# A change to a kernel

A Trainium2 kernel in raw Bass for eight cores. Each change is traced through the code before it is run; then its result is given, and at the end why.

## The reference

~~~python
import jax, jax.numpy as jnp
from jax import lax
import numpy as np
D_MODEL = 1024
BATCH = 8
SEQ = 2048
DEPTH = 1
CHUNK = 64
N_META = 16
Q_BLOCK = 128
N_HEADS_A = 8
HEAD_DIM_A = 64
ATTN_WIDTH = N_HEADS_A * HEAD_DIM_A
KV_LATENT = 128
IDX_HEADS = 8
IDX_DIM = 32
TOPK_MAX = 256
ATTN_SCALE = HEAD_DIM_A ** -0.5
IDX_SCALE = (IDX_HEADS ** -0.5) * (IDX_DIM ** -0.5)
POOL_WINDOWS = (2, 4, 8, 16)
POOL_WIDTH = 512
POOL_GROUP = POOL_WIDTH // len(POOL_WINDOWS)
IN_SIZES = (ATTN_WIDTH, KV_LATENT, IDX_HEADS * IDX_DIM, IDX_DIM, IDX_HEADS, POOL_WIDTH, 2 * D_MODEL)
IN_WIDTH = sum(IN_SIZES)
N_GROUPS = 4
EXPERTS_PER_GROUP = 8
TOP_E = 2
EXPERT_HIDDEN = 256
EPS = 1e-6
kernel_name = 'hybrid_dsa_pool_hmoe_stream_block'
def _rmsnorm(x, g):
    xf = x.astype(jnp.float32)
    y = xf * lax.rsqrt(jnp.mean(xf * xf, axis=-1, keepdims=True) + EPS)
    return (y * g.astype(jnp.float32)).astype(x.dtype)
def _chunk_ids(n):
    p = jnp.arange(n, dtype=jnp.int32)
    return jnp.where(p < N_META, 0, 1 + (p - N_META) // CHUNK)
def _sparse_attention(q_abs, iq, iw, c, ik, w_uv, k_top):
    B, T, _ = c.shape
    nb = -(-T // Q_BLOCK)
    pad = nb * Q_BLOCK - T
    key_chunk = _chunk_ids(T)
    q_chunk = _chunk_ids(nb * Q_BLOCK).reshape(nb, Q_BLOCK)
    def to_blocks(a):
        a = jnp.pad(a, [(0, 0), (0, pad)] + [(0, 0)] * (a.ndim - 2))
        return jnp.moveaxis(a.reshape((B, nb, Q_BLOCK) + a.shape[2:]), 1, 0)
    def block(args):
        qa, qi, qw, qc = args
        admissible = key_chunk[None, :] <= qc[:, None]
        rel = jax.nn.relu(jnp.einsum('bqhd,bsd->bqhs', qi, ik))
        score = jnp.einsum('bqhs,bqh->bqs', rel, qw)
        score = jnp.where(admissible[None], score, -jnp.inf)
        _, sel = lax.top_k(score, k_top)
        valid = key_chunk[sel] <= qc[None, :, None]
        c_sel = jax.vmap(lambda cb, ib: cb[ib])(c, sel)
        logits = jnp.einsum('bqhc,bqkc->bqhk', qa, c_sel).astype(jnp.float32) * ATTN_SCALE
        logits = jnp.where(valid[:, :, None, :], logits, -jnp.inf)
        p = jax.nn.softmax(logits, axis=-1).astype(c.dtype)
        o_lat = jnp.einsum('bqhk,bqkc->bqhc', p, c_sel)
        o = jnp.einsum('bqhc,chd->bqhd', o_lat, w_uv)
        return o.reshape(B, Q_BLOCK, ATTN_WIDTH)
    out = lax.map(block, (to_blocks(q_abs), to_blocks(iq), to_blocks(iw), q_chunk))
    return jnp.moveaxis(out, 0, 1).reshape(B, nb * Q_BLOCK, ATTN_WIDTH)[:, :T]
def _multiscale_pool(v, w_pool, pool_scale):
    B, T, _ = v.shape
    G = len(POOL_WINDOWS)
    vg = v.reshape(B, T, G, POOL_GROUP).astype(jnp.float32)
    cs = jnp.concatenate([jnp.zeros((B, 1, G, POOL_GROUP), jnp.float32), jnp.cumsum(vg, axis=1)], axis=1)
    pos = jnp.arange(1, T + 1, dtype=jnp.float32)
    outs = []
    for g, w in enumerate(POOL_WINDOWS):
        csg = cs[:, :, g]
        lower = jnp.concatenate([jnp.zeros((B, w - 1, POOL_GROUP), jnp.float32), csg[:, :T - w + 1]], axis=1)
        mean = (csg[:, 1:] - lower) / jnp.minimum(pos, float(w))[None, :, None]
        outs.append(mean - vg[:, :, g])
    d = jnp.stack(outs, axis=2).astype(v.dtype)
    y = jnp.einsum('btgc,gcd->btgd', d, w_pool).reshape(B, T, POOL_WIDTH)
    return y * pool_scale
def _hier_moe(u, w_gr, b_gr, w_er, b_er, w_gate, w_up, w_down):
    B, T, D = u.shape
    uf = u.reshape(B * T, D)
    g_logits = (uf @ w_gr).astype(jnp.float32) + b_gr.astype(jnp.float32)
    g_probs = jax.nn.softmax(g_logits, axis=-1)
    g_sel = jnp.argmax(g_logits, axis=-1)
    p_g = jnp.take_along_axis(g_probs, g_sel[:, None], axis=1)[:, 0]
    e_logits = jnp.einsum('nd,dge->nge', uf, w_er).astype(jnp.float32) + b_er.astype(jnp.float32)
    e_sel = jnp.take_along_axis(e_logits, g_sel[:, None, None], axis=1)[:, 0]
    top_v, top_i = lax.top_k(e_sel, TOP_E)
    p_e = jax.nn.softmax(top_v, axis=-1)
    within = jnp.sum(jax.nn.one_hot(top_i, EXPERTS_PER_GROUP, dtype=jnp.float32) * p_e[..., None], axis=1)
    gate = (jax.nn.one_hot(g_sel, N_GROUPS, dtype=jnp.float32)[:, :, None]
            * within[:, None, :] * p_g[:, None, None]).astype(u.dtype)
    y = jnp.zeros_like(uf)
    for g in range(N_GROUPS):
        hg = jax.nn.silu(jnp.einsum('nd,edf->nef', uf, w_gate[g])) * jnp.einsum('nd,edf->nef', uf, w_up[g])
        y = y + jnp.einsum('nef,efd->nd', hg * gate[:, g, :, None], w_down[g])
    return y.reshape(B, T, D)
def setup_inputs(seed: int = 0) -> dict:
    key = jax.random.key(seed)
    ks = jax.random.split(key, 21)
    f32 = jnp.float32
    D, L = D_MODEL, DEPTH
    nrm = lambda k, shape, fan: jax.random.normal(k, shape, f32) * (fan ** -0.5)
    gain = lambda k, shape: 1.0 + 0.02 * jax.random.normal(k, shape, f32)
    return {
        'x': jax.random.normal(ks[0], (BATCH, SEQ, D), f32),
        'meta_tokens': jax.random.normal(ks[1], (N_META, D), f32),
        'norm1_g': gain(ks[2], (L, D)),
        'w_in': nrm(ks[3], (L, D, IN_WIDTH), D),
        'kv_norm_g': gain(ks[4], (L, KV_LATENT)),
        'w_uk': nrm(ks[5], (L, KV_LATENT, N_HEADS_A, HEAD_DIM_A), KV_LATENT),
        'w_uv': nrm(ks[6], (L, KV_LATENT, N_HEADS_A, HEAD_DIM_A), KV_LATENT),
        'w_pool': nrm(ks[7], (L, len(POOL_WINDOWS), POOL_GROUP, POOL_GROUP), POOL_GROUP),
        'pool_scale': gain(ks[8], (L, POOL_WIDTH)),
        'w_branch_attn': nrm(ks[9], (L, ATTN_WIDTH, D), ATTN_WIDTH),
        'w_branch_pool': nrm(ks[10], (L, POOL_WIDTH, D), POOL_WIDTH),
        'w_out': nrm(ks[11], (L, D, D), D),
        'norm2_g': gain(ks[12], (L, D)),
        'w_group_router': nrm(ks[13], (L, D, N_GROUPS), D),
        'b_group_router': 0.01 * jax.random.normal(ks[14], (L, N_GROUPS), f32),
        'w_expert_router': nrm(ks[15], (L, D, N_GROUPS, EXPERTS_PER_GROUP), D),
        'b_expert_router': 0.01 * jax.random.normal(ks[16], (L, N_GROUPS, EXPERTS_PER_GROUP), f32),
        'w_expert_gate': nrm(ks[17], (L, N_GROUPS, EXPERTS_PER_GROUP, D, EXPERT_HIDDEN), D),
        'w_expert_up': nrm(ks[18], (L, N_GROUPS, EXPERTS_PER_GROUP, D, EXPERT_HIDDEN), D),
        'w_expert_down': nrm(ks[19], (L, N_GROUPS, EXPERTS_PER_GROUP, EXPERT_HIDDEN, D), EXPERT_HIDDEN),
        'final_norm_g': gain(ks[20], (D,)),
    }
def reference(x, meta_tokens, norm1_g, w_in, kv_norm_g, w_uk, w_uv, w_pool, pool_scale,
              w_branch_attn, w_branch_pool, w_out, norm2_g, w_group_router, b_group_router,
              w_expert_router, b_expert_router, w_expert_gate, w_expert_up, w_expert_down,
              final_norm_g):
    B, S, D = x.shape
    k_top = min(TOPK_MAX, S // 4)
    meta = jnp.broadcast_to(meta_tokens.astype(x.dtype)[None], (B, N_META, D))
    h = jnp.concatenate([meta, x], axis=1)
    T = S + N_META
    split_at = [int(v) for v in np.cumsum(IN_SIZES)[:-1]]
    for l in range(DEPTH):
        u = _rmsnorm(h, norm1_g[l])
        q, c, iq, ik, iw, pv, gates = jnp.split(u @ w_in[l], split_at, axis=-1)
        q = q.reshape(B, T, N_HEADS_A, HEAD_DIM_A)
        c = _rmsnorm(c, kv_norm_g[l])
        q_abs = jnp.einsum('bthd,chd->bthc', q, w_uk[l])
        iq = iq.reshape(B, T, IDX_HEADS, IDX_DIM)
        iw = iw * IDX_SCALE
        attn = _sparse_attention(q_abs, iq, iw, c, ik, w_uv[l], k_top)
        pool = _multiscale_pool(pv, w_pool[l], pool_scale[l])
        g_attn, g_pool = jnp.split(jax.nn.sigmoid(gates), 2, axis=-1)
        merged = g_attn * (attn @ w_branch_attn[l]) + g_pool * (pool @ w_branch_pool[l])
        h = h + merged @ w_out[l]
        h = h + _hier_moe(_rmsnorm(h, norm2_g[l]), w_group_router[l], b_group_router[l],
                          w_expert_router[l], b_expert_router[l], w_expert_gate[l],
                          w_expert_up[l], w_expert_down[l])
    return _rmsnorm(h, final_norm_g)[:, N_META:]
~~~

## The kernel

This version passes the check below. Parts that the changes do not touch are left out, as marked.

~~~python
import math
from contextlib import ExitStack
import numpy as np
import concourse.bass as bass
import concourse.mybir as mybir
from concourse.bass_utils import run_bass_kernel_spmd
F32 = mybir.dt.float32
BF16 = mybir.dt.bfloat16
ALU = mybir.AluOpType
AF = mybir.ActivationFunctionType
AX = mybir.AxisListType
P = 128
D = 1024
KC = 8
NT = 16
TX = 2048
T = 2064
EPS = 1e-6
ATTN_SCALE = 64 ** -0.5
# ... lines 20 to 24 left out
N_EXP = 32
I32 = mybir.dt.int32
CAP = 192
FAR = 1.0e6
HW = D + 2
# ... lines 30 to 43 left out
        self.dma = dma
class Prog:
# ... lines 46 to 55 left out
    def B(self, *key):
        b = self.bufs.get(key)
        if b is None:
            b = Buf(key)
            self.bufs[key] = b
        return b
# ... lines 62 to 96 left out
    def op(self, eng, fn, reads=(), writes=()):
        ps = [b for b in reads if b.name[0] == 'psum']
        if ps:
            writes = list(writes) + [b for b in ps if b not in writes]
            reads = [b for b in reads if b.name[0] != 'psum']
        idx = len(self.ops[eng])
        tok = ('c', eng, idx)
        waits = self._resolve(eng, self._deps(reads, writes))
        self.ops[eng].append(Op(fn, waits, None))
        self._commit(tok, eng, reads, writes)
        return tok
    def dma(self, q, out, in_, reads=(), writes=(), **kw):
        return self.start_dma(q, lambda e: e.dma_start(out=out, in_=in_, **kw), reads, writes)
    def gather(self, out, table, idx, limit, reads=(), writes=()):
        return self.start_dma('pool', lambda e: e.indirect_dma_start(
            out=out, out_offset=None, in_=table, in_offset=bass.IndirectOffsetOnAxis(ap=idx, axis=0),
            bounds_check=self.limit(e, limit), oob_is_err=False), reads, writes)
    def scatter(self, table, idx, in_, limit, reads=(), writes=()):
        return self.start_dma('pool', lambda e: e.indirect_dma_start(
            out=table, out_offset=bass.IndirectOffsetOnAxis(ap=idx, axis=0), in_=in_, in_offset=None,
            bounds_check=self.limit(e, limit), oob_is_err=False), reads, writes)
# ... lines 118 to 121 left out
    def start_dma(self, q, fn, reads, writes):
# ... lines 123 to 133 left out
        self.ops[q].append(Op(fn, waits, did))
# ... lines 135 to 137 left out
    def barrier(self):
# ... lines 139 to 148 left out
        for e in ENGS:
            mine = set(t for t in toks if not (t[0] == 'c' and t[1] == e and e == 'pe'))
            waits = self._resolve(e, mine)
            if waits:
                self.ops[e].append(Op(None, waits, None))
    def branch_on(self, flag, deps):
        for e in ENGS:
            waits = self._resolve(e, self._deps(deps, ()))
            self.ops[e].append(Op(None, waits, None))
# ... lines 158 to 164 left out
        self.first = ({e: self.ops[e][self.cut[e]:] for e in ENGS}, self.dma_info)
# ... lines 166 to 225 left out
def mk_ap(base, extra_off, dims):
    return bass.AP(base.tensor, base.offset + extra_off, dims)
def pstep(ap):
    return ap.ap[0][0]
def build(debug=None):
# ... lines 231 to 234 left out
    def din(name, shape):
        return nc.dram_tensor(name, list(shape), F32, kind="ExternalInput").ap()
# ... lines 237 to 254 left out
    weu_d = din("w_eu", [N_EXP, D, 256])
    wed_d = din("w_ed", [N_EXP, 256, D])
# ... lines 257 to 259 left out
    csel_d = din("c_sel8", [32, 8 * 128])
    cinv_d = din("c_invcnt", [128, 16])
    cpow_d = din("c_pow2", [128, NIT + 2])
    croute_d = din("c_route", [128, 560])
    wtab_d = nc.dram_tensor("expert_bf", [N_EXP, 128, 6144], BF16, kind="Internal").ap()
    urow_d = nc.dram_tensor("u_rows", [TX, D], BF16, kind="Internal").ap()
    hrow_d = nc.dram_tensor("h_rows", [TX, HW], F32, kind="Internal").ap()
    out_d = nc.dram_tensor("out", [TX, D], F32, kind="ExternalOutput").ap()
    dbg_out = {}
    pg = Prog(nc)
    B = pg.B
    with ExitStack() as es:
# ... lines 272 to 275 left out
        for nm, nb in (('R0', R0_B), ('R1', R1_B), ('R2', R2_B), ('R3', R3_B)):
# ... lines 277 to 280 left out
        def carve(nm, dtype, shape):
            h, nb = arenas[nm]
            esz = 2 if dtype == BF16 else 4
            n = 1
            for s in shape[1:]:
                n *= s
            off = (cursor[nm] + 63) // 64 * 64
            assert off + n * esz <= nb, (nm, off, n * esz, nb, shape)
            cursor[nm] = off + n * esz
            hv = h if dtype == F32 else h.bitcast(dtype)
            ap = hv[0:shape[0], off // esz: off // esz + n]
            if len(shape) == 3:
                ap = ap.rearrange("p (a b) -> p a b", a=shape[1])
            elif len(shape) == 4:
                ap = ap.rearrange("p (a b c) -> p a b c", a=shape[1], b=shape[2])
            return ap
        def carve_at(nm, off, dtype, shape):
            save = cursor[nm]
            cursor[nm] = off
            ap = carve(nm, dtype, shape)
            assert (off + 63) // 64 * 64 == off
            cursor[nm] = save
            return ap
        for nm in arenas:
            reset(nm)
        banks = [es.enter_context(nc.psum_tensor("ps%d" % i, [P, 512], F32)) for i in range(8)]
        banks_bf = [b.bitcast(BF16) for b in banks]
        PB = [B('psum', i) for i in range(8)]
        uT = carve('R0', BF16, [P, KC, T])
        off_idle = (cursor['R0'] + 63) // 64 * 64
        gbc = [carve('R0', F32, [P, D]) for _ in range(2)]
# ... lines 312 to 314 left out
        junk_off = (cursor['R0'] + 63) // 64 * 64
# ... lines 316 to 358 left out
        def late_consts():
# ... lines 360 to 362 left out
            pg.dma('sp', pscale, pscale_d.rearrange("o (g p) -> p (o g)", p=128), writes=[B('pscale')],
                   allow_slow_non_contiguous=True)
# ... lines 365 to 374 left out
        def rmsnorm_to_uT(src2d, src_bufs, rows, col0, gb, gb_buf, tag):
# ... lines 376 to 379 left out
            pg.op('act', lambda e: e.activation(out=junkbf[0:rows, 0:D], in_=src2d[0:rows], func=AF.Square,
                                                accum_out=ss[0:rows]),
# ... lines 382 to 404 left out
        eps_t = carve('R0', F32, [P, 1])
# ... lines 406 to 674 left out
        for x_ in range(N_EXP):
# ... lines 676 to 856 left out
            def weigh(n_):
                pg.op('dve', lambda e: e.scalar_tensor_tensor(
                    out=dds[:, n_ - 1:n_], in0=cnts[:, n_ - 1:n_], scalar=KTOP - 0.5, in1=Wc[:, n_ - 1:n_],
                    op0=ALU.is_ge, op1=ALU.mult), reads=[CNT[n_], WC[0]], writes=[DD[n_]])
# ... lines 861 to 960 left out
        def load_wg(grp, w=()):
            s_ = grp % 2
# ... lines 963 to 972 left out
        for p in range(-4, NT):
            steps = []
# ... lines 975 to 982 left out
            if p >= 0:
                g0 = first_of_p[p]
                steps = [(0.95, ('D', g)) for g in range(g0, g0 + 2 * (ordr[p] + 2))]
# ... lines 986 to 1004 left out
            acc, done = 0.0, 0
# ... lines 1006 to 1008 left out
            for n, (w, (kind, what)) in enumerate(body):
                if kind == 'S':
                    what()
                else:
# ... lines 1013 to 1016 left out
                    if attend_values(what):
                        pp, q = flow[what][0], flow[what][1]
# ... lines 1019 to 1026 left out
                done = max(done, upto)
# ... lines 1028 to 1036 left out
        mergedT = carve('R3', BF16, [P, 8, TX])
        cursor['R2'] = 16384
        w_out = carve('R2', BF16, [P, 8, D])
        off_wout_end = cursor['R2']
        sA = [carve('R2', F32, [P, 512]) for _ in range(2)]
        sP = [carve('R2', F32, [P, 512]) for _ in range(2)]
        run_tail = stop_after >= 5
        w_r = carve_at('R2', 12288, BF16, [P, KC, 36])
# ... lines 1045 to 1064 stand in the diff
        def load_x(t):
            j, s = walk[t], t % 8
            pg.dma('sp', xr[s], x_d[128 * j:128 * (j + 1), :], writes=[B('xr', s, 0), B('xr', s, 1)])
        if run_tail:
            for t in range(4):
                load_x(t)
            load_w(0)
# ... lines 1072 to 1131 left out
        flag = carve('R2', I32, [P, 1])
        far = carve('R2', F32, [P, 1])
        gate_all = carve('R2', F32, [P, NT, 32])
        xsel = [carve_at('R0', stats_off, BF16, [P, NT, 64]),
                carve_at('R2', cursor['R2'] - 2048, BF16, [P, NT, 64])]
        assert cursor['R2'] <= 16384
        cursor['R2'] = off_wout_end
# ... lines 1139 to 1153 stand in the diff
        sqj = carve_at('R1', 28672, BF16, [P, D])
        ohx = [carve_at('R0', off_idle + 2048 * i, F32, [P, NT, 32]) for i in range(2)]
        RT = 12288
        rconst = carve_at('R1', RT, F32, [P, 560])
        tri_bf = carve_at('R1', RT + 2240, BF16, [P, 128])
        ones_m = carve_at('R1', RT + 2496, BF16, [P, 128])
        iota_bf = carve_at('R1', RT + 2752, BF16, [P, 256])
        ovf = carve_at('R1', RT + 3264, BF16, [P, 2])
        cc = carve_at('R1', RT + 3328, F32, [P, 2, 48])
        cw = carve_at('R1', RT + 3712, F32, [P, 3, 48])
# ... lines 1164 to 1174 stand in the diff
                load_x(t)
            pg.dma('sp', rconst, croute_d, writes=[B('rconst')])
            load_w(1)
# ... lines 1178 to 1180 left out
            pg.op('pool', lambda e: e.tensor_copy(out=tri_bf, in_=rconst[:, 0:128]), reads=[B('rconst')], writes=[B('tri')])
# ... lines 1182 to 1184 left out
            def join(t):
# ... lines 1186 to 1204 left out
                pg.op('act', lambda e: e.activation(out=rstd2[:, j:j + 1], in_=ssq[:, j:j + 1], func=AF.Sqrt,
                                                    scale=1.0 / D, bias=eps_t),
                      reads=[B('ssq', j), B('eps')], writes=[B('rs', j)])
            def scale_rows(t):
                j, k, s = walk[t], t % 4, t % 8
                hb = [B('xr', s, 0), B('xr', s, 1)]
# ... lines 1211 to 1245 left out
            def rvv(n):
                a_ = rv[:, off[0]:off[0] + n]
                off[0] += n
                return a_
            gmax, gsum, pgp, m1, m2, dm, ed, den, p1, p2 = [rvv(NT) for _ in range(10)]
# ... lines 1251 to 1253 left out
            rank1, rank2, mx1, mx2 = rvv(NT), rvv(NT), rvv(NT), rvv(NT)
# ... lines 1255 to 1257 left out
            NH = NT // 2
            RVS = [B('rv', 0), B('rv', 1)]
# ... lines 1260 to 1264 left out
            def route(g):
                j0 = NH * g
                RV = B('rv', g)
                steps = []
# ... lines 1269 to 1279 left out
                    dv(lambda e: e.tensor_tensor(out=o3, in0=o3, in1=down, op=ALU.mult), [B('rconst')])
# ... lines 1281 to 1286 left out
                g4 = mk_ap(goh, 4 * j0, [[pr, 128], [4, NH], [1, 4], [0, 8]])
# ... lines 1288 to 1292 left out
                dv(lambda e: e.tensor_tensor(out=v3(cut(oh1, 8), 8), in0=v3(cut(esel, 8), 8), in1=spread(m1, 8), op=ALU.is_ge))
                first_of(oh1, mx1, down8, 8)
                dv(lambda e: e.scalar_tensor_tensor(out=cut(esel2, 8), in0=cut(oh1, 8), scalar=-BIG, in1=cut(esel, 8),
                                                    op0=ALU.mult, op1=ALU.add))
                dv(lambda e: e.tensor_reduce(out=cut(m2, 1), in_=v3(cut(esel2, 8), 8), axis=AX.X, op=ALU.max))
                dv(lambda e: e.tensor_tensor(out=v3(cut(oh2, 8), 8), in0=v3(cut(esel2, 8), 8), in1=spread(m2, 8), op=ALU.is_ge))
                first_of(oh2, mx2, down8, 8)
                hs = slice(j0, j0 + NH)
# ... lines 1301 to 1307 stand in the diff
                                           reads=[B('ohx', 0, g), B('ohx', 1, g)], writes=[B('hot', g)]))
                c0 = 32 * j0
                rkb = banks[RKB][:, c0:c0 + 256]
                def ranks(e):
                    e.matmul(rkb, lhsT=tri_bf, rhs=hot[:, hs].rearrange("p a b -> p (a b)"), start=True, stop=False)
                    if g == 1:
                        for j in range(NH):
# ... lines 1315 to 1317 left out
                    for j in range(j0, j0 + NH - 1):
                        n = j0 + NH - 1 - j
                        last = e.matmul(banks[RKB][:, 32 * (j + 1):c0 + 256], lhsT=ones_m,
                                        rhs=mk_ap(hot, 32 * j, [[pstep(hot), 128], [0, n], [1, 32]]),
                                        start=False, stop=(n == 1))
                    return last
                steps.append(lambda: pg.op('pe', ranks, reads=[B('tri'), B('ones_m'), B('hot', 0), B('hot', 1)] if g else
                                           [B('tri'), B('ones_m'), B('hot', 0)], writes=[PB[RKB]]))
                rk3 = rkb.rearrange("p (a b) -> p a b", a=NH)
                for k_, rk in ((0, rank1), (1, rank2)):
# ... lines 1328 to 1344 stand in the diff
                                                     reads=[B('ohx', k_, g), PB[RKB]], writes=[B('prod')]))
                    steps.append(lambda rk=rk: pg.op('dve', lambda e: e.tensor_reduce(out=cut(rk, 1), in_=prod, axis=AX.X,
                                                                                      op=ALU.add),
                                                     reads=[B('prod')], writes=[RV]))
                for n_ in range(NT):
                    j, k_ = j0 + n_ // 2, n_ % 2
# ... lines 1351 to 1365 left out
            for t in range(NT + 4):
# ... lines 1367 to 1374 left out
                if t == 4:
                    load_w(2)
                if t == 8:
                    load_w(3)
                if 3 <= t < NT + 3:
                    score_rows(t - 3)
                if t >= NH + 3:
# ... lines 1382 to 1388 stand in the diff
            def dv(fn, extra=()):
                pg.op('dve', fn, reads=[RV] + RVS + list(extra), writes=[RV] + RVS)
            dv(lambda e: e.tensor_tensor(out=mx1, in0=rank1, in1=rank2, op=ALU.max))
            dv(lambda e: e.tensor_reduce(out=rmax[:, 0:1], in_=mx1, axis=AX.X, op=ALU.max))
            pg.op('dve', lambda e: e.tensor_scalar(out=ovf[:, 0:1], in0=rmax[:, 0:1], scalar1=float(cap_test), scalar2=None,
                                                   op0=ALU.is_ge), reads=[RV], writes=[B('ovf')])
# ... lines 1395 to 1398 left out
            CW = B('cw')
            pg.op('dve', lambda e: e.tensor_copy(out=cc[:, :, 0:32], in_=la), reads=[PB[PLB]], writes=[CW])
            pg.op('dve', lambda e: e.tensor_copy(out=cc[0:64, :, 32:48], in_=lc[0:64, :, :, 0]), reads=[PB[PLC]], writes=[CW])
            pg.op('dve', lambda e: e.tensor_copy(out=cc[64:128, :, 32:48], in_=lc[64:128, :, :, 1]), reads=[PB[PLC]], writes=[CW])
            def cwop(fn, w=()):
                pg.op('dve', fn, reads=[CW], writes=[CW] + list(w))
            cwop(lambda e: e.tensor_scalar(out=cw[:, 0, :], in0=cc[:, 0, :], scalar1=0.5, scalar2=FAR,
# ... lines 1406 to 1419 stand in the diff
            pg.op('dve', lambda e: e.tensor_copy(out=flag, in_=banks[RTB][:, 0:1]), reads=[PB[RTB]], writes=[B('flag')])
        def probs():
            pg.op('act', lambda e: e.activation(out=gex, in_=gex, func=AF.Exp), reads=[RV] + RVS, writes=[RV] + RVS)
            dv(lambda e: e.tensor_reduce(out=gsum, in_=v3(gex, 4), axis=AX.X, op=ALU.add))
            dv(lambda e: e.reciprocal(out=pgp, in_=gsum))
            dv(lambda e: e.tensor_tensor(out=dm, in0=m2, in1=m1, op=ALU.subtract))
            pg.op('act', lambda e: e.activation(out=ed, in_=dm, func=AF.Exp), reads=[RV] + RVS, writes=[RV] + RVS)
            dv(lambda e: e.tensor_scalar(out=den, in0=ed, scalar1=1.0, scalar2=None, op0=ALU.add))
            dv(lambda e: e.reciprocal(out=p1, in_=den))
            dv(lambda e: e.tensor_tensor(out=p2, in0=ed, in1=p1, op=ALU.mult))
            dv(lambda e: e.tensor_tensor(out=p1, in0=p1, in1=pgp, op=ALU.mult))
            dv(lambda e: e.tensor_tensor(out=p2, in0=p2, in1=pgp, op=ALU.mult))
        n_exp = N_EXP
        urows = [B('u_row', j) for j in range(NT)]
# ... lines 1434 to 1477 stand in the diff
        hidm = [carve_at('R0', 29184 + 768 * i, BF16, [P, 2, CAP]) for i in range(3)]
        silm = [carve_at('R0', 24576 + 1536 * i, F32, [P, 2 * CAP]) for i in range(3)]
        xTm = [carve_at('R3', 3072 * i, BF16, [P, KC, CAP]) for i in range(4)]
        early = [B('xn2', k) for k in range(4)]
        def turn(i):
            for q in range(3):
                bk = nxt('mtp', [0, 1])
                xq = xg[i % 2][q]
                def tps(e, bk=bk, xq=xq):
                    last = None
                    for kc in range(KC):
                        last = e.transpose(out=banks_bf[bk][:, kc * 128:(kc + 1) * 128],
                                           in_=xq.rearrange("t (p k) -> t k p", k=KC)[:, kc, :], identity=ident_bf)
                    return last
                pg.op('pe', tps, reads=[B('xg', i % 2, q), B('ident_bf')], writes=[PB[bk]])
                src = banks_bf[bk][:, 0:1024].rearrange("p (a b) -> p a b", a=KC)
                dst = [xTm[(2 * i + s) % 4] for s in range(2)]
                al = late_r3 if i < 2 else []
                if q < 2:
                    pg.op('act', lambda e, src=src, d=dst[q]: e.copy(out=d[:, :, 0:128], in_=src),
                          reads=[PB[bk]], writes=[B('xTm', (2 * i + q) % 4, 0)] + al)
                else:
                    for s in range(2):
                        pg.op('dve', lambda e, src=src, d=dst[s], s=s: e.tensor_copy(
                            out=d[:, :, 128:192], in_=src[:, :, 64 * s:64 * s + 64]),
                            reads=[PB[bk]], writes=[B('xTm', (2 * i + s) % 4, 1)] + al)
        def expand(x_):
# ... lines 1505 to 1507 left out
            for bk, base in ((bG, 0), (bU, 2048)):
                def mm(e, bk=bk, base=base):
                    last = None
                    for fh in range(2):
                        for kc in range(KC):
                            c_ = base + 256 * kc + 128 * fh
                            last = e.matmul(banks[bk][:, CAP * fh:CAP * (fh + 1)], lhsT=w[:, c_:c_ + 128],
                                            rhs=xt_[:, kc, :], start=(kc == 0), stop=(kc == KC - 1))
                    return last
                pg.op('pe', mm, reads=[B('wgu', x_ % NWB), B('xTm', x_ % 4, 0), B('xTm', x_ % 4, 1)], writes=[PB[bk]])
            si, hi = x_ % 3, x_ % 3
            pg.op('act', lambda e: e.activation(out=silm[si], in_=banks[bG][:, 0:2 * CAP], func=AF.Silu),
                  reads=[PB[bG]], writes=[B('silm', si)] + (early if x_ < 3 else []))
# ... lines 1521 to 1564 stand in the diff
                        for f in range(2):
                            last = e.matmul(banks[bk][lo:hi_, 0:512], lhsT=hd[:, f, t0:t1_],
                                            rhs=w[:, 4096 + 1024 * f + 512 * hh:4096 + 1024 * f + 512 * (hh + 1)],
# ... lines 1568 to 1608 stand in the diff
        rowb = [carve_at('R0', xt_off + 2048 * i, BF16, [P, D]) for i in range(4)]
        hacc = carve_at('R1', 0, F32, [P, NT, D])
        for j in range(NT):
            pg.dma('sp', hacc[:, j, :], hrow_d[128 * j:128 * (j + 1), 0:D], reads=[B('h_row', j)],
                   writes=[B('hacc', j, 0), B('hacc', j, 1)])
        for j in range(NT):
# ... lines 1615 to 1621 left out
                                       in_=rowb[k].rearrange("t (p k) -> t k p", k=KC)[:, kc, :], identity=ident_bf)
                return last
            pg.op('pe', tpr, reads=[B('rowb', k), B('ident_bf')], writes=[PB[bk]])
# ... lines 1625 to 1630 stand in the diff
        wpg4 = mk_ap(t1, 0, [[pr, 128], [8, NT], [0, 4], [1, 8]])
        gout = gate_all.rearrange("p a (g e) -> p a g e", g=4)
        pg.op('dve', lambda e: e.tensor_tensor(out=gout, in0=goh4, in1=wpg4, op=ALU.mult),
              reads=[RV] + RVS, writes=[B('gate', j) for j in range(NT)])
        reset('R3')
        n_exp = debug.get('n_exp', N_EXP if stop_after >= 6 else 0)
        wg_e = [carve('R3', BF16, [P, KC, 256]) for _ in range(2)]
# ... lines 1638 to 1641 left out
        def load_gu(e_):
            s = e_ % 2
            al = (lambda q: [B('R3a')]) if e_ < 2 else (lambda q: [])
# ... lines 1645 to 1691 left out
        for t_ in range(G_ + LAG if n_exp > 0 else 0):
# ... lines 1693 to 1698 left out
            if u_ >= 0:
                e2, m_ = u_ // 8, u_ % 8
# ... lines 1701 to 1704 left out
        if run_tail:
            pg.dma('sp', gbc[0], gf_d.partition_broadcast(128), writes=[B('gbc', 0)])
            for j in range(NT):
                hb = [B('hacc', j, 0), B('hacc', j, 1)]
                pg.op('act', lambda e, j=j: e.activation(out=junkbf[:, 0:D], in_=hacc[:, j, :], func=AF.Square,
                                                         accum_out=ssq[:, j:j + 1]),
# ... lines 1711 to 1715 left out
            for j in range(NT):
                hb = [B('hacc', j, 0), B('hacc', j, 1)]
# ... lines 1718 to 1768 left out
        w_out=f(inputs['w_out']).reshape(D, D),
# ... lines 1770 to 1789 left out
~~~

## The check

Each version is built for the chip and then run in the instruction-level simulator with its race detector on. The run must end, and the outputs must be finite and agree with the reference within bounds. A version can fail by a data race, a semaphore race, a deadlock, NaN or inf, wrong values, a read of memory that it has not written, or a refusal by the build. The simulator fills memory that was never written with NaN and refuses most reads of bytes that still belong to an earlier tile. The race detector takes semaphore waits and drains, with what follows from them, as order. Queue order serves between TensorE's matmuls and transposes, except in the row-tile case below; on another engine it does not order a compute instruction's write after an earlier compute instruction's read, whatever the distance. It also counts as data races, when nothing orders them, two engines on one PSUM bank and 32-partition quadrant, reads included; two matmuls from different row tiles of one tiling mode into one bank and quadrant; and two Pool instructions in which different Q7 cores both read or both write the same 16 partitions, the cores being counted from each operand's start partition. A wait on an engine's compute instruction covers its earlier compute instructions. Most reads of SBUF or PSUM bytes last written under another tensor's name are refused, padding included.

## Change 1, to the kernel above

~~~diff
--- before.py
+++ after.py
@@ -1045,20 +1045,17 @@
         rbias = carve_at('R2', 12864, F32, [P, 36])
         xr = [carve_at('R1', 32768 + 4096 * ((i + 4) % 8), F32, [P, D]) for i in range(8)]
         walk = list(range(NT))
-        w_offs = [('R2', 0), ('R0', 0), ('R0', 12288), ('R1', 0), ('R2', 16384), ('R1', 12288)]
+        w_offs = [('R2', 0), ('R0', 0), ('R0', 12288), ('R1', 0)]
         NWB = len(w_offs)
         wbuf = [carve_at(r_, o_, BF16, [P, 6144]) for r_, o_ in w_offs]
-        w_alias = {}
-        def expert_at(x_):
-            return 8 * (x_ % 4) + x_ // 4
         def load_gu_w(x_):
-            s, ex = x_ % NWB, expert_at(x_)
+            s, ex = x_ % NWB, x_
             pg.dma('sp', wbuf[s][:, 0:4096], wtab_d[ex, :, 0:4096], reads=[B('wtab', ex, q) for q in range(2)],
-                   writes=[B('wgu', s)] + w_alias.get(x_, []))
+                   writes=[B('wgu', s)])
         def load_d_w(x_):
-            s, ex = x_ % NWB, expert_at(x_)
+            s, ex = x_ % NWB, x_
             pg.dma('sp', wbuf[s][:, 4096:6144], wtab_d[ex, :, 4096:6144], reads=[B('wtab', ex, 2)],
-                   writes=[B('wdn', s)] + w_alias.get(x_, []))
+                   writes=[B('wdn', s)])
         def load_w(x_):
             load_gu_w(x_)
             load_d_w(x_)
@@ -1139,15 +1136,13 @@
         rv = carve('R2', F32, [P, 1700])
         lg_all = carve('R2', F32, [P, NT, 36])
         idx_g = carve('R2', I32, [P, 48])
-        idx_h = carve('R2', I32, [P, 48])
-        idx_o = carve('R2', I32, [P, 48])
+        idx_0 = carve('R2', I32, [P, 48])
+        idx_1 = carve('R2', I32, [P, 48])
         cursor['R3'] = 33088
-        sec = carve('R3', F32, [P, 48])
         kk = carve('R3', F32, [P, 48])
         nk = carve('R3', F32, [P, 48])
         pp = carve('R3', F32, [P, NT, 2])
         sq3 = carve('R3', F32, [P, 48])
-        gk = carve('R3', F32, [P, 48])
         xn2 = [carve_at('R0', 24576 + 2048 * i, BF16, [P, D]) for i in range(4)]
         uTs = [carve_at('R1', 24576 + 2048 * i, BF16, [P, KC, 128]) for i in range(2)]
         t32 = carve_at('R0', junk_off, F32, [P, D])
@@ -1164,11 +1159,8 @@
         hot = carve_at('R1', RT + 4288, BF16, [P, NT, 32])
         rsel = [carve_at('R1', RT + 5312 + 512 * i, BF16, [P, 256]) for i in range(8)]
         prod = carve_at('R1', RT + 9408, F32, [P, NT // 2, 32])
-        jt = carve_at('R1', RT + 10432, F32, [P, 2, NT])
         RTMP = [B('rconst'), B('tri'), B('ones_m'), B('iota'), B('ovf'), B('cw'), B('hot', 0), B('hot', 1), B('prod')] + \
-            [B('rsel', i) for i in range(8)] + [B('jt', k_, g) for k_ in range(2) for g in range(2)]
-        w_alias[4] = [B('w_out')]
-        w_alias[5] = RTMP
+            [B('rsel', i) for i in range(8)]
         if run_tail:
             pg.dma('sp', gbc[1], g2_d.partition_broadcast(128), writes=[B('gbc', 1)])
             for t in range(4, 8):
@@ -1301,7 +1293,7 @@
                 for k_, oh in ((0, oh1), (1, oh2)):
                     ob4 = mk_ap(oh, 8 * j0, [[pr, 128], [8, NH], [0, 4], [1, 8]])
                     steps.append(lambda k_=k_, ob4=ob4: pg.op('dve', lambda e: e.tensor_tensor(
-                        out=ohx[k_][:, hs].rearrange("p a (e g) -> p a g e", g=4), in0=g4, in1=ob4, op=ALU.mult),
+                        out=ohx[k_][:, hs].rearrange("p a (g e) -> p a g e", g=4), in0=g4, in1=ob4, op=ALU.mult),
                         reads=[RV], writes=[B('ohx', k_, g)]))
                 steps.append(lambda: pg.op('dve', lambda e: e.tensor_tensor(out=hot[:, hs], in0=ohx[0][:, hs],
                                                                             in1=ohx[1][:, hs], op=ALU.add),
@@ -1328,17 +1320,10 @@
                     steps.append(lambda k_=k_: pg.op('dve', lambda e: e.tensor_tensor(
                         out=xsel[k_][:, hs, 0:32], in0=ohx[k_][:, hs], in1=mk_ap(rconst, 416, [[pstep(rconst), 128], [0, NH], [0, 32]]),
                         op=ALU.mult), reads=[B('ohx', k_, g), B('rconst')], writes=[B('xsel', k_, g, 0)]))
-                    jrow = rconst[:, 384 + 16 * k_ + j0:384 + 16 * k_ + j0 + NH]
-                    jk = mk_ap(jt, NT * k_ + j0, [[pstep(jt), 128], [1, NH], [0, 32]])
-                    steps.append(lambda k_=k_: pg.op('dve', lambda e: e.tensor_tensor(
-                        out=jt[:, k_, hs], in0=mx1[:, hs], in1=mx2[:, hs], op=ALU.is_gt if k_ else ALU.is_lt),
-                        reads=[RV], writes=[B('jt', k_, g)]))
-                    steps.append(lambda k_=k_, jrow=jrow: pg.op('dve', lambda e: e.scalar_tensor_tensor(
-                        out=jt[:, k_, hs], in0=jt[:, k_, hs], scalar=32.0, in1=jrow, op0=ALU.mult, op1=ALU.add),
-                        reads=[B('rconst'), B('jt', k_, g)], writes=[B('jt', k_, g)]))
-                    steps.append(lambda k_=k_, jk=jk: pg.op('dve', lambda e: e.tensor_tensor(
-                        out=xsel[k_][:, hs, 32:64], in0=ohx[k_][:, hs], in1=jk, op=ALU.mult),
-                        reads=[B('ohx', k_, g), B('jt', k_, g)], writes=[B('xsel', k_, g, 1)]))
+                    jrow = mk_ap(rconst, 384 + 16 * k_ + j0, [[pstep(rconst), 128], [1, NH], [0, 32]])
+                    steps.append(lambda k_=k_, jrow=jrow: pg.op('dve', lambda e: e.tensor_tensor(
+                        out=xsel[k_][:, hs, 32:64], in0=ohx[k_][:, hs], in1=jrow, op=ALU.mult),
+                        reads=[B('ohx', k_, g), B('rconst')], writes=[B('xsel', k_, g, 1)]))
                 for k_, rk in ((0, rank1), (1, rank2)):
                     steps.append(lambda k_=k_: pg.op('dve', lambda e: e.tensor_tensor(out=prod, in0=ohx[k_][:, hs], in1=rk3,
                                                                                       op=ALU.mult),
@@ -1382,7 +1367,6 @@
                     for _ in range(6):
                         if first_half:
                             first_half.pop(0)()
-            load_w(4)
             for f in first_half + route(1):
                 f()
             RV = B('rvx')
@@ -1406,14 +1390,9 @@
                                            op0=ALU.is_lt, op1=ALU.mult))
             cwop(lambda e: e.scalar_tensor_tensor(out=cw[:, 1, :], in0=cc[:, 1, :], scalar=128.0, in1=cc[:, 0, :],
                                                   op0=ALU.mult, op1=ALU.add))
-            cwop(lambda e: e.tensor_scalar(out=sec, in0=cc[:, 1, :], scalar1=31.5, scalar2=None, op0=ALU.is_ge), [B('sec')])
-            cwop(lambda e: e.scalar_tensor_tensor(out=cc[:, 1, :], in0=sec, scalar=-32.0, in1=cc[:, 1, :],
-                                                  op0=ALU.mult, op1=ALU.add))
-            cwop(lambda e: e.scalar_tensor_tensor(out=cw[:, 1, :], in0=sec, scalar=-4096.0, in1=cw[:, 1, :],
-                                                  op0=ALU.mult, op1=ALU.add))
-            cwop(lambda e: e.tensor_scalar(out=kk, in0=cc[:, 1, :], scalar1=15.5, scalar2=None, op0=ALU.is_ge), [B('kk')])
             cwop(lambda e: e.scalar_tensor_tensor(out=cw[:, 2, :], in0=cw[:, 1, :], scalar=-1.0, in1=cw[:, 0, :],
                                                   op0=ALU.add, op1=ALU.add))
+            cwop(lambda e: e.tensor_scalar(out=kk, in0=cc[:, 1, :], scalar1=15.5, scalar2=None, op0=ALU.is_ge), [B('kk')])
             cwop(lambda e: e.scalar_tensor_tensor(out=cw[:, 2, :], in0=kk, scalar=-2048.0, in1=cw[:, 2, :],
                                                   op0=ALU.mult, op1=ALU.add))
             cwop(lambda e: e.tensor_copy(out=idx_g, in_=cw[:, 2, :]), [B('idx_g')])
@@ -1434,44 +1413,28 @@
         hrows = [B('h_row', j) for j in range(NT)]
         xrs = [B('xr', s_, hh) for s_ in range(8) for hh in range(2)]
         late_r3 = [B('R3a')]
-        hr = [carve_at('R1', 32768 + 4160 * i, F32, [P, HW]) for i in range(7)]
-        hr += [carve_at('R3', 12288 + 4160 * i, F32, [P, HW]) for i in range(5)]
-        ob = [carve_at('R1', 24576, F32, [P, D]), carve_at('R1', 28672, F32, [P, D]), t32,
-              carve_at('R2', 28672, F32, [P, D]), gbc[1]]
-        ob_alias = [[B('uTs', 0), B('uTs', 1)], [B('sqj')], [B('t32')], [B('w_out')], [B('gbc', 1)]]
+        hr = [carve_at('R3', 12288 + 4160 * i, F32, [P, HW]) for i in range(5)] + [carve_at('R0', junk_off, F32, [P, HW])]
+        yo = [carve_at('R2', 16384 + 4096 * i, F32, [P, D]) for i in range(3)]
+        ysb = [carve_at('R1', 32768 + 4096 * i, F32, [P, D]) for i in range(8)]
+        ysb += [carve_at('R1', 12288 + 4096 * i, F32, [P, D]) for i in range(5)]
+        ysb += [carve_at('R2', 28672, F32, [P, D]), gbc[1]]
+        ysb_alias = [[B('xr', (s_ + 4) % 8, hh) for hh in range(2)] for s_ in range(8)] + [RTMP] * 3
+        ysb_alias += [[B('uTs', 0), B('uTs', 1)], [B('sqj')], [B('w_out')], [B('gbc', 1)]]
         def pull(i):
             for q, col in ((0, 2 * i), (1, 2 * i + 1), (2, 32 + i)):
                 pg.gather(xg[i % 2][q], urow_d, idx_g[:, col:col + 1], TX - 1,
                           reads=[B('idx_g')] + urows, writes=[B('xg', i % 2, q)])
-        def pull_h(i):
-            for q, col in ((0, 2 * i), (1, 2 * i + 1), (2, 32 + i)):
-                n = 3 * (i % 4) + q
-                al = [] if i > 3 else xrs if n < 7 else late_r3
-                pg.gather(hr[n], hrow_d, idx_g[:, col:col + 1], TX - 1,
-                          reads=[B('idx_g'), B('pp_row')] + hrows + [B('h_upd', i % 2, q_) for q_ in range(3)],
-                          writes=[B('hr', n, 0), B('hr', n, 1)] + al)
         if run_tail:
             pull(0)
             pull(1)
-            CW2 = [CW, B('sec')]
-            pg.op('dve', lambda e: e.scalar_tensor_tensor(out=cw[:, 0, :], in0=sec, scalar=FAR, in1=cw[:, 2, :],
-                                                          op0=ALU.mult, op1=ALU.add), reads=CW2, writes=[CW])
-            pg.op('dve', lambda e: e.tensor_copy(out=idx_h, in_=cw[:, 0, :]), reads=[CW], writes=[B('idx_h')])
-            pg.op('dve', lambda e: e.tensor_scalar(out=nk, in0=sec, scalar1=-FAR, scalar2=FAR, op0=ALU.mult, op1=ALU.add),
-                  reads=[B('sec')], writes=[B('nk')])
+            pg.op('dve', lambda e: e.scalar_tensor_tensor(out=cw[:, 0, :], in0=kk, scalar=FAR, in1=cw[:, 2, :],
+                                                          op0=ALU.mult, op1=ALU.add), reads=[CW, B('kk')], writes=[CW])
+            pg.op('dve', lambda e: e.tensor_copy(out=idx_0, in_=cw[:, 0, :]), reads=[CW], writes=[B('idx_0')])
+            pg.op('dve', lambda e: e.tensor_scalar(out=nk, in0=kk, scalar1=-FAR, scalar2=FAR, op0=ALU.mult, op1=ALU.add),
+                  reads=[B('kk')], writes=[B('nk')])
             pg.op('dve', lambda e: e.tensor_tensor(out=cw[:, 1, :], in0=nk, in1=cw[:, 2, :], op=ALU.add),
                   reads=[CW, B('nk')], writes=[CW])
-            pg.op('dve', lambda e: e.tensor_copy(out=idx_o, in_=cw[:, 1, :]), reads=[CW], writes=[B('idx_o')])
-            pg.op('dve', lambda e: e.tensor_scalar(out=nk, in0=kk, scalar1=-1.0, scalar2=1.0, op0=ALU.mult, op1=ALU.add),
-                  reads=[B('kk'), B('nk')], writes=[B('nk')])
-            probs()
-            for k_, pw in ((0, p1), (1, p2)):
-                pg.op('dve', lambda e, k_=k_, pw=pw: e.tensor_copy(out=pp[:, :, k_], in_=pw), reads=[RV] + RVS,
-                      writes=[B('pp', k_)])
-            pg.dma('sp', hrow_d.rearrange("(j p) d -> p j d", p=128)[:, :, D:D + 2], pp, reads=[B('pp', 0), B('pp', 1)],
-                   writes=[B('pp_row')], allow_slow_non_contiguous=True)
-            load_w(5)
-            pull_h(0)
+            pg.op('dve', lambda e: e.tensor_copy(out=idx_1, in_=cw[:, 1, :]), reads=[CW], writes=[B('idx_1')])
         pg.branch_on(flag[0:1, 0:1], [B('flag')])
         pg.dma('sp', gbc[0], gf_d.partition_broadcast(128),
                writes=[B('gbc', 0)] + [B('ohx', k_, g) for k_ in range(2) for g in range(2)])
@@ -1521,44 +1484,18 @@
             pg.op('dve', lambda e: e.tensor_tensor(
                 out=hidm[hi].rearrange("p a b -> p (a b)"), in0=silm[si], in1=banks[bU][:, 0:2 * CAP], op=ALU.mult),
                 reads=[B('silm', si), PB[bU]], writes=[B('hidm', hi)] + (early if x_ < 3 else []))
-        obc = [0]
-        def spread_out(n, col, o):
-            pg.op('dve', lambda e: e.reciprocal(out=sq3[:, col:col + 1], in_=sq3[:, col:col + 1]),
-                  reads=[B('sq3', col)], writes=[B('sq3', col)])
-            pg.op('dve', lambda e: e.scalar_tensor_tensor(
-                out=ob[o], in0=hr[n][:, 0:D], scalar=sq3[:, col:col + 1], in1=gbc[0], op0=ALU.mult, op1=ALU.mult),
-                reads=[B('hr', n, 0), B('hr', n, 1), B('sq3', col), B('gbc', 0)], writes=[B('ob', o)])
-            pg.scatter(out_d, idx_o[:, col:col + 1], ob[o], TX - 1, reads=[B('idx_o'), B('ob', o)], writes=[B('out', col)])
-        def settle(n, col, q, i):
-            o = obc[0] % 5
-            first = ob_alias[o] if obc[0] < 5 else []
-            obc[0] += 1
-            hb = [B('hr', n, 0), B('hr', n, 1)]
-            pg.op('act', lambda e: e.activation(out=ob[o], in_=hr[n][:, 0:D], func=AF.Square,
-                                                accum_out=sq3[:, col:col + 1]),
-                  reads=hb, writes=[B('ob', o), B('sq3', col)] + first)
-            pg.scatter(hrow_d, idx_h[:, col:col + 1], hr[n], TX - 1, reads=[B('idx_h')] + hb,
-                       writes=[B('h_upd', i % 2, q)])
-            return (n, col, o)
-        def weigh(n, col):
-            hb = [B('hr', n, 0), B('hr', n, 1)]
-            pg.op('dve', lambda e: e.tensor_scalar(out=gk[:, col:col + 1], in0=hr[n][:, D + 1:D + 2], scalar1=kk[:, col:col + 1],
-                                                   scalar2=None, op0=ALU.mult), reads=hb + [B('kk')], writes=[B('gk', col)])
-            pg.op('dve', lambda e: e.scalar_tensor_tensor(
-                out=gk[:, col:col + 1], in0=hr[n][:, D:D + 1], scalar=nk[:, col:col + 1], in1=gk[:, col:col + 1],
-                op0=ALU.mult, op1=ALU.add), reads=hb + [B('nk'), B('gk', col)], writes=[B('gk', col)])
         def project(x_):
             w, hd = wbuf[x_ % NWB], hidm[x_ % 3]
             i = x_ // 2
             p0 = 64 * (x_ % 2)
-            done = []
             for sub in range(2):
-                n = 3 * (i % 4) + (x_ % 2 if sub == 0 else 2)
+                q = x_ % 2 if sub == 0 else 2
+                n = 3 * (i % 5) + q
                 col = x_ if sub == 0 else 32 + i
                 lo, hi_ = (0, 128) if sub == 0 else (p0, p0 + 64)
                 t0, t1_ = (0, 128) if sub == 0 else (128, 192)
-                if sub == 0 or x_ % 2 == 0:
-                    weigh(n, col)
+                part = 2 if sub == 0 else x_ % 2
+                al = ysb_alias[n] if i < 5 else []
                 for hh in range(2):
                     bk = nxt('my', [6, 7])
                     def mm(e, bk=bk, hh=hh, lo=lo, hi_=hi_, t0=t0, t1_=t1_):
@@ -1568,41 +1505,89 @@
                                             start=(f == 0), stop=(f == 1))
                         return last
                     pg.op('pe', mm, reads=[B('hidm', x_ % 3), B('wdn', x_ % NWB)], writes=[PB[bk]])
-                    pg.op('dve', lambda e, bk=bk, hh=hh, n=n, col=col, lo=lo, hi_=hi_: e.scalar_tensor_tensor(
-                        out=hr[n][lo:hi_, 512 * hh:512 * (hh + 1)], in0=banks[bk][lo:hi_, 0:512],
-                        scalar=gk[lo:hi_, col:col + 1], in1=hr[n][lo:hi_, 512 * hh:512 * (hh + 1)],
-                        op0=ALU.mult, op1=ALU.add),
-                        reads=[PB[bk], B('gk', col), B('hr', n, hh)], writes=[B('hr', n, hh)])
+                    dst = ysb[n][lo:hi_, 512 * hh:512 * (hh + 1)]
+                    yb = B('ysb', n, part, hh)
+                    if hh == 0 or sub == 1:
+                        pg.op('act', lambda e, bk=bk, dst=dst, lo=lo, hi_=hi_: e.copy(out=dst, in_=banks[bk][lo:hi_, 0:512]),
+                              reads=[PB[bk]], writes=[yb] + al)
+                    else:
+                        pg.op('dve', lambda e, bk=bk, dst=dst, lo=lo, hi_=hi_: e.tensor_copy(out=dst, in_=banks[bk][lo:hi_, 0:512]),
+                              reads=[PB[bk]], writes=[yb] + al)
                 if sub == 0 or x_ % 2 == 1:
-                    done.append(settle(n, col, x_ % 2 if sub == 0 else 2, i))
-            return done
+                    pg.scatter(out_d, idx_1[:, col:col + 1], ysb[n], TX - 1, reads=[B('idx_1')] + ybufs(n, q),
+                               writes=[B('y_row', col)])
+        def ybufs(n, q):
+            return [B('ysb', n, pt, hh) for pt in ((2,) if q < 2 else (0, 1)) for hh in range(2)]
+        def cols(i):
+            return ((0, 2 * i), (1, 2 * i + 1), (2, 32 + i))
+        def fetch(i):
+            g = i // 4
+            ready = [B('y_row', c_) for c_ in list(range(8 * g, 8 * g + 8)) + list(range(32 + 4 * g, 36 + 4 * g))]
+            for q, col in cols(i):
+                n = 3 * (i % 2) + q
+                pg.gather(hr[n], hrow_d, idx_0[:, col:col + 1], TX - 1, reads=[B('idx_0'), B('pp_row')] + hrows,
+                          writes=[B('hr', n)] + ([B('t32')] if i == 1 and n == 5 else []))
+            for q, col in cols(i):
+                pg.gather(yo[q], out_d, idx_0[:, col:col + 1], TX - 1, reads=[B('idx_0')] + ready,
+                          writes=[B('yo', q)])
+        def combine(i):
+            for q, col in cols(i):
+                n, m_ = 3 * (i % 2) + q, 3 * (i % 5) + q
+                for src, pc, rb in ((ysb[m_], 0, ybufs(m_, q)), (yo[q], 1, [B('yo', q)])):
+                    pg.op('dve', lambda e, src=src, pc=pc, n=n: e.scalar_tensor_tensor(
+                        out=hr[n][:, 0:D], in0=src, scalar=hr[n][:, D + pc:D + pc + 1], in1=hr[n][:, 0:D],
+                        op0=ALU.mult, op1=ALU.add), reads=rb + [B('hr', n)], writes=[B('hr', n)])
+                pg.op('act', lambda e, n=n, col=col, m_=m_: e.activation(
+                    out=ysb[m_], in_=hr[n][:, 0:D], func=AF.Square, accum_out=sq3[:, col:col + 1]),
+                    reads=[B('hr', n)], writes=ybufs(m_, q) + [B('sq3', col)])
+        def finish_rows(i):
+            for q, col in cols(i):
+                pg.op('act', lambda e, col=col: e.activation(out=sq3[:, col:col + 1], in_=sq3[:, col:col + 1], func=AF.Sqrt,
+                                                             scale=1.0 / D, bias=eps_t),
+                      reads=[B('sq3', col), B('eps')], writes=[B('sq3', col)])
+            for q, col in cols(i):
+                n = 3 * (i % 2) + q
+                pg.op('dve', lambda e, col=col: e.reciprocal(out=sq3[:, col:col + 1], in_=sq3[:, col:col + 1]),
+                      reads=[B('sq3', col)], writes=[B('sq3', col)])
+                pg.op('dve', lambda e, n=n, col=col: e.scalar_tensor_tensor(
+                    out=hr[n][:, 0:D], in0=hr[n][:, 0:D], scalar=sq3[:, col:col + 1], in1=gbc[0], op0=ALU.mult, op1=ALU.mult),
+                    reads=[B('hr', n), B('sq3', col), B('gbc', 0)], writes=[B('hr', n)])
+                pg.scatter(out_d, idx_0[:, col:col + 1], hr[n][:, 0:D], TX - 1, reads=[B('idx_0'), B('hr', n)],
+                           writes=[B('out', col)])
         turn(0)
-        owed = []
-        for x_ in range(N_EXP + 2):
+        for x_ in range(N_EXP + 12):
+            m, odd = x_ // 2, x_ % 2
+            if x_ == 3:
+                for n in range(5):
+                    pg.op('pool', lambda e, n=n: e.memset(hr[n], 0.0), writes=[B('hr', n)] + late_r3)
+                for q in range(3):
+                    pg.op('pool', lambda e, q=q: e.memset(yo[q], 0.0), writes=[B('yo', q), B('w_out')])
+            if x_ == 2:
+                probs()
+                for k_, pw in ((0, p1), (1, p2)):
+                    pg.op('dve', lambda e, k_=k_, pw=pw: e.tensor_copy(out=pp[:, :, k_], in_=pw), reads=[RV] + RVS,
+                          writes=[B('pp', k_)])
+                pg.dma('act', hrow_d.rearrange("(j p) d -> p j d", p=128)[:, :, D:D + 2], pp, reads=[B('pp', 0), B('pp', 1)],
+                       writes=[B('pp_row')], allow_slow_non_contiguous=True)
             if x_ < N_EXP:
                 expand(x_)
                 if x_ + NWB < N_EXP:
                     load_gu_w(x_ + NWB)
-            if x_ % 2 == 0 and x_ // 2 + 1 < N_EXP // 2:
-                turn(x_ // 2 + 1)
-                if x_ // 2 + 2 < N_EXP // 2:
-                    pull(x_ // 2 + 2)
-            fresh = []
+            if not odd and m + 1 < N_EXP // 2:
+                turn(m + 1)
+                if m + 2 < N_EXP // 2:
+                    pull(m + 2)
             if 0 < x_ <= N_EXP:
-                fresh = project(x_ - 1)
+                project(x_ - 1)
                 if x_ - 1 + NWB < N_EXP:
                     load_d_w(x_ - 1 + NWB)
-            if x_ % 2 == 1 and x_ // 2 + 1 < N_EXP // 2:
-                pull_h(x_ // 2 + 1)
-            owed += fresh
-            if x_ % 2 == 0 or x_ > N_EXP - 1:
-                for n, col, o in owed:
-                    pg.op('act', lambda e, col=col: e.activation(out=sq3[:, col:col + 1], in_=sq3[:, col:col + 1], func=AF.Sqrt,
-                                                                 scale=1.0 / D, bias=eps_t),
-                          reads=[B('sq3', col), B('eps')], writes=[B('sq3', col)])
-                for a_ in owed:
-                    spread_out(*a_)
-                owed = []
+            c_ = m - 4
+            if not odd and 0 <= c_ - 1 < 16:
+                combine(c_ - 1)
+            if odd and 0 <= c_ - 1 < 16:
+                finish_rows(c_ - 1)
+            if odd and 0 <= c_ < 16:
+                fetch(c_)
         pg.barrier()
         pg.second()
         pg.barrier()
@@ -1625,6 +1610,7 @@
             pg.op('act', lambda e, bk=bk, j=j: e.copy(
                 out=uT[:, :, 16 + 128 * j:16 + 128 * (j + 1)],
                 in_=banks_bf[bk][:, 0:1024].rearrange("p (a b) -> p a b", a=KC)), reads=[PB[bk]], writes=[B('uT', j)])
+        probs()
         dv(lambda e: e.tensor_tensor(out=v3(t1, 8), in0=v3(oh1, 8), in1=bc_last(p1, 8), op=ALU.mult))
         dv(lambda e: e.tensor_tensor(out=v3(t2, 8), in0=v3(oh2, 8), in1=bc_last(p2, 8), op=ALU.mult))
         dv(lambda e: e.tensor_tensor(out=t1, in0=t1, in1=t2, op=ALU.add))
~~~

### Trace

**Step 1. Inventory in diff order.**
- Weight slots: `w_offs` drops from 6 to 4. `expert_at` and `w_alias` go, so expert order is natural.
- Small tiles: `idx_h/idx_o` become `idx_0/idx_1`. `sec`, `gk` and `jt` go, and `RTMP` loses the jt names.
- `route`: `ohx` columns change from (e g) to (g e). `xsel` upper half now multiplies by `jrow` directly.
- `load_w(4)`, the `sec` arithmetic, pre-branch `probs()`, the `pp` store, `load_w(5)` and `pull_h(0)` go.
- New tiles: `hr` 6, `yo` 3, `ysb` 15 with `ysb_alias`.
- `project` now copies PSUM to `ysb` and scatters second-choice rows to `out_d`. `fetch`, `combine` and `finish_rows` are new.
- The loop grows to `N_EXP + 12`, with memsets at 3 and `probs()` plus the `pp` store (ACT queue) at 2. The second branch gains `probs()`.

**Step 2. Expert order.** Old column 4e+g matched `8 * (x_ % 4) + x_ // 4`. The new column is 8g+e, from `g4` strides [1,4],[0,8] and `ob4` strides [0,4],[1,8], and `ex = x_`. Both sides moved together. The rank matmuls treat the 32 columns independently.

**Step 3. Indices.** `cc[:,1]` carries j+16k if `rconst[384:416]` holds 0 to 31, which the removed threshold 31.5 after adding 32 and the kept 15.5 threshold agree with. `cw2 = 128*(j+16k) + cc0 - 1 + FAR*(empty)`, less 2048 when `kk`=1, gives the token. `idx_0 = cw2 + FAR*kk` skips second choices. `nk = FAR*(1-kk)`, so `idx_1` skips first choices. An empty slot has about 1e6 in both and exceeds `TX - 1`. Values up to 31 are exact in bf16. Weights: `ysb` takes column D (p1) and `yo` takes D+1 (p2), which is right for a kk=0 slot.

**Step 4. Space.**
- `ysb[0..7]`: R1 32768 to 65536, the `xr` extent. `xr` i sits at slot (i+4)%8, matching the alias list.
- `ysb[8..10]`: R1 12288 to 24576. The routing temporaries end at 12288+9408+1024 = 22720, covered by `RTMP`.
- 11 covers both `uTs`, 12 covers `sqj`, 13 is R2 28672 to 32768 (`w_out`), and 14 is `gbc[1]`. The alias list has 8+3+4 = 15 entries.
- `yo`: R2 16384 to 28672, inside `w_out`, clear of 13. The memset names `w_out`.
- `hr[0..4]`: R3 12288 to 33032, below 33088, and above `xTm` (ends at 12288).
- Weights: R1 0 to 12288 and R0 0 to 24576 stay disjoint from these.

**Step 5. Is the group complete at fetch?** A token's two choices lie in one group. `fetch(c_)` runs at x_=2c_+9. fetch(0) at x_=9 follows project(7) at x_=8, and fetch(4) at 17 follows project(15) at 16. fetch(3), at 15, needs only group 0. The `ready` list names columns 8g to 8g+7 and 32+4g to 35+4g, each written as `B('y_row', col)`; column 35 is scattered in project(7). No name is read before it exists.

**Step 6. Ring reuse.** combine(i) is at 2i+10, finish_rows(i) at 2i+11, then fetch(i+1) at 2i+11.
- `yo`: fetched for i+1 after combine(i) read it; `B('yo', q)` is written by the gather, so it waits.
- `hr`: fetch(i+1) takes the parity last used by i-1, whose finish_rows was at 2i+9. Its scatter reads `B('hr', n)`, so the gather waits.
- `ysb`: pair i+5 first projects at 2i+11, after combine(i). The Square writes `ybufs`, which the scatter read and combine read, so it waits for both.
- Last: fetch(15) at 39, combine(15) at 40, finish_rows(15) at 41. The loop reaches 43, so nothing is dropped.

**Step 7. Does DRAM `out_d` race?** Each row gets one y scatter, one `yo` gather and one final scatter. y to gather is ordered by `ready`, and gather to final by combine and `hr`. Other concurrent indirect DMAs on `out_d` touch disjoint rows. Would whole-table overlap be charged? In the passing code, settle's scatter to `hrow_d` for pair m and `pull_h(m+1)` share no buffer name because of `i % 2`, so that program already depends on row-level treatment. Every fetched row exists: each token has a second-choice slot unless capacity overflows, and then the other branch runs.

**Step 8. Stored probabilities.** `pp` goes to `hrow_d` at x_=2, and every fetch reads `B('pp_row')`. `gex` and `p1` live in R2 above `off_wout_end`=32768, so weight slots and `yo` miss them. The in-place Exp appears once in each branch. How `second()` restores dependency state is unseen. An ACT DMA is a legal hardware-descriptor queue; its bookkeeping in `start_dma` is left out.

**Step 9. Skipped gather rows.** combine reads all 128 partitions. `hr[0..4]` and `yo` are zeroed at x_=3, before fetch at 9. `ysb` is fully written: 128 rows for q<2, 64+64 for q=2. `hr[5]` is not memset. Its first 4096 bytes held `t32`, which is finite, and the gather names `B('t32')` at i=1. Its last 8 bytes, read as per-partition scalars, lie past `t32`. Is anything live or unwritten there? The tile that starts at `junk_off` is left out. `junkbf[0:rows, 0:D]` being a slice suggests a wider tile, perhaps 2064 bf16 = 4128 bytes, which would hold 4104. Printed lines show neither a live neighbour nor a missing write, so this stays open without being a finding. Later stale rows are bounded: finish_rows normalises them, and zero rows get sqrt(eps).

**Step 10. Neighbours and PSUM.** Banks 6 and 7 pass from PE to ACT or DVE; `op` turns PSUM reads into writes, so the next matmul waits for the copy. The copies keep the same partition range in and out, fp32, on legal engines. The removed DVE `weigh` took only its own `gk` waits with it. Pool memsets all start at partition 0, so each core keeps its own partitions. The Square writes `accum_out` to a unique `sq3` column; Sqrt, reciprocal and the scale read it through `B('sq3', col)`. `gbc[0]` is loaded after the branch and named in finish_rows.

**Step 11. Weight slots.** `load_gu_w(x_+4)` follows expand(x_) and `load_d_w(x_+3)` follows project(x_-1). Both write the names those matmuls read. Preloads 0 to 3 remain at the start, t=4 and t=8, and the removed 4 and 5 are now loaded by the loop at x_=0 and 1 onward.

**Step 12. Weighing.** No printed line gives a race, a cycle or a wrong row. The riskiest new access is the `yo` gather from `out_d`, closed by `ready` in `fetch`. The residual risk is the final 8 bytes of `hr[5]`, which would show as NaN, then the unseen ACT queue handling. A pass is the forecast.

Verdict before the run: it passes the check (chance of passing: 73 in 100).

### Result

The version passed the check. It also gave the right result on a Trainium2 chip.

## Why change 1 passed

A near version produced NaN or inf:

~~~text
NonfiniteError: dt.float32@R3_set+5152:[[8704, 128], [1, 1024]]_acted has 5 nonfinite elements, 0.003814697265625%
~~~

From that version to this one (the hunks that bear on the fault; 3 others are left out):

~~~diff
--- before.py
+++ after.py
@@ -1528,8 +1527,8 @@
                 n = 3 * (i % 2) + q
                 pg.gather(hr[n], hrow_d, idx_0[:, col:col + 1], TX - 1, reads=[B('idx_0'), B('pp_row')] + hrows,
-                          writes=[B('hr', n)] + ([] if i > 1 else late_r3 if n < 5 else [B('t32')]))
+                          writes=[B('hr', n)] + ([B('t32')] if i == 1 and n == 5 else []))
             for q, col in cols(i):
-                pg.gather(yo[q], yrow_d, idx_0[:, col:col + 1], TX - 1, reads=[B('idx_0')] + ready,
-                          writes=[B('yo', q)] + ([B('w_out')] if i == 0 else []))
+                pg.gather(yo[q], out_d, idx_0[:, col:col + 1], TX - 1, reads=[B('idx_0')] + ready,
+                          writes=[B('yo', q)])
         def combine(i):
             for q, col in cols(i):
@@ -1539,7 +1538,7 @@
                         out=hr[n][:, 0:D], in0=src, scalar=hr[n][:, D + pc:D + pc + 1], in1=hr[n][:, 0:D],
                         op0=ALU.mult, op1=ALU.add), reads=rb + [B('hr', n)], writes=[B('hr', n)])
-                pg.op('act', lambda e, n=n, col=col, q=q: e.activation(
-                    out=yo[q], in_=hr[n][:, 0:D], func=AF.Square, accum_out=sq3[:, col:col + 1]),
-                    reads=[B('hr', n)], writes=[B('yo', q), B('sq3', col)])
+                pg.op('act', lambda e, n=n, col=col, m_=m_: e.activation(
+                    out=ysb[m_], in_=hr[n][:, 0:D], func=AF.Square, accum_out=sq3[:, col:col + 1]),
+                    reads=[B('hr', n)], writes=ybufs(m_, q) + [B('sq3', col)])
         def finish_rows(i):
             for q, col in cols(i):
@@ -1559,4 +1558,9 @@
         for x_ in range(N_EXP + 12):
             m, odd = x_ // 2, x_ % 2
+            if x_ == 3:
+                for n in range(5):
+                    pg.op('pool', lambda e, n=n: e.memset(hr[n], 0.0), writes=[B('hr', n)] + late_r3)
+                for q in range(3):
+                    pg.op('pool', lambda e, q=q: e.memset(yo[q], 0.0), writes=[B('yo', q), B('w_out')])
             if x_ == 2:
                 probs()
~~~

It could most easily have broken in `combine`, which reads all 128 partitions although `gather` skips rows whose index exceeds `TX - 1`. With `bounds_check` and `oob_is_err=False`, a skipped row is taken to keep its old bytes, which is what the memsets presume. The `x_ == 3` block clears them: `memset(hr[n], 0.0)` for five tiles and `memset(yo[q], 0.0)` for three, before the first `fetch` at 9.

The near version had no memsets. The message's offset 5152 is in fp32 elements, so 20608 bytes = 12288 + 4160·2, which is `hr[2]`. Its shape is the Square's input `hr[n][:, 0:D]`. The 5 nonfinite elements of 131072 are 0.0038%.

Skipped rows there held earlier R3 contents, including the two scalar columns, and `yo` lay over bf16 `w_out`. It also wrote the Square into `yo[q]`, so a skipped row fed its squares into the next `combine`. The passing code writes them to `ysb[m_]`, which `project` refills. Whether raw bytes or repeated squaring made the 5 values is likely one of the two; the message names neither.

Such rows also carry skipped scatter indices, so on a chip the near version's outputs would likely be unharmed (not run). The `out_d` merge does not explain the message.

The trace in hindsight. The forecast was right. Step 9 decided it: skipped rows, and `hr[0..4]` and `yo` zeroed at 3, before `fetch` at 9. Step 12 nevertheless named the `yo` gather with `ready` as riskiest.

Step 3, "An empty slot has about 1e6 in both": `kk` is 0, so `nk` is FAR and `idx_1` is about 2e6; only `idx_0` is about 1e6. Both are skipped.

Step 10, "took only its own `gk` waits with it": `weigh` also read both `hr` halves, `kk` and `nk`.

Step 9's width of `junkbf` was a guess, and step 8's ACT queue and `second()` rest on left-out lines. The pass settles the ACT queue and the last 8 bytes of `hr[5]` for this run; it gives no width for `junkbf`, and nothing printed shows that the branch after `second()` was taken. Step 7's row-level treatment also held.

To carry over. When indirect gathers that skip out-of-range rows feed full-partition arithmetic, check what each destination tile holds before its first gather, scalar columns included, and whether a scratch output written back into that tile feeds skipped rows again.
